# A change to a kernel

A Trainium2 kernel in raw Bass. Each change is traced through the code before it is run; then its result is given, and at the end why.

## The inputs

From the reference program:

~~~python
D_MODEL = 1024
BATCH = 1
SEQ = 256
DEPTH = 2
CHUNK = 64
N_META = 16
D_MIX = D_MODEL
D_POOL = D_MIX // 4
D_CONV = D_MIX // 4
D_RET = D_MIX - D_POOL - D_CONV
POOL_WINDOWS = (2, 4, 8, 16)
N_POOL_GROUPS = len(POOL_WINDOWS)
POOL_GROUP = D_POOL // N_POOL_GROUPS
CONV_WIDTH = 31
RET_HEADS = 4
RET_HEAD_DIM = D_RET // RET_HEADS
ROPE_BASE = 10000.0
D_FF = ((8 * D_MODEL // 3 + 63) // 64) * 64
D_IN = D_POOL + 2 * D_CONV + 4 * D_RET
DEEPNORM_ALPHA = (2.0 * DEPTH) ** 0.25
DEEPNORM_BETA = (8.0 * DEPTH) ** -0.25
LN_EPS = 1e-5
GRID_W = 64
CTX_LEN = 256
EPS = 1e-6
NEG_INF = -1e30
NA_HEADS = 8
NA_HEAD_DIM = 64
NA_WIN_ROWS = 8
NA_WIN_COLS = 16
NA_WIDTH = NA_HEADS * NA_HEAD_DIM
ML_HEADS = 4
ML_HEAD_DIM = 128
ML_WIDTH = ML_HEADS * ML_HEAD_DIM
ML_CHUNK = 128
ML_CONV = 3
ML_GATES = 4 * ML_HEADS
EVEN_IN = 3 * NA_WIDTH + 4 * ML_WIDTH + ML_GATES
EVEN_OUT = NA_WIDTH + ML_WIDTH
MLA_HEADS = 16
MLA_NOPE = 64
MLA_ROPE = 32
MLA_V = 64
MLA_Q_RANK = 256
FFN_CONV = 3
def setup_inputs(seed=0):
    out = dict(first_inputs(seed))
    for name, value in second_inputs(seed + 1).items():
        if name != "x":
            out[name + "_2"] = value
    return out
def setup_inputs(seed=0):
    import zlib
    import numpy as np
    out = dict(_drawn_inputs(seed))
    spreads = {}
    factors = {'pool_scale': 5.704,
     'conv_db': 8.0,
     'conv_ln_g': 5.882,
     'conv_ln_b': 8.0,
     'ret_gn_g': 5.728,
     'ffn_conv_b_2': 4.321,
     'ev_conv_b_2': 8.0,
     'ev_rpb_2': 8.0,
     'od_q_norm_g_2': 8.0,
     'od_kv_norm_g_2': 3.17}
    for name, (base, spread) in spreads.items():
        noise = np.random.default_rng([zlib.crc32(name.encode()), seed]).standard_normal(out[name].shape)
        drawn = base * np.exp(spread * noise) if base else spread * noise
        out[name] = jnp.asarray(drawn.astype(out[name].dtype))
    for name, factor in factors.items():
        out[name] = (out[name] * factor).astype(out[name].dtype)
    return out
~~~

## The kernel

This version passes the check below. Parts that the changes do not touch are left out, as marked.

~~~python
import math
from contextlib import ExitStack
import numpy as np
import concourse.bass as bass
from concourse import mybir
ALU = mybir.AluOpType
ACT = mybir.ActivationFunctionType
AX = mybir.AxisListType
F32 = mybir.dt.float32
F32R = mybir.dt.float32r
P = 128
D = 1024
# ... lines 13 to 28 left out
NAH, NAD = 8, 64
MLH = 4
# ... lines 31 to 35 left out
SLOTS = 4
ADA_RING = 3
POOL_STEPS = 9
# ... lines 39 to 54 left out
NA_TILES = 12
V_LNG, V_LNB, V_PS, V_DW, V_DB, V_CG, V_CB, V_GN = 0, 24, 48, 50, 112, 114, 116, 118
NV = 122
def build(nc, A, out):
    with ExitStack() as ctx:
        def sem(name):
            return ctx.enter_context(nc.semaphore(name))
        AREAS = {"S": (0, 2624), "X": (2624, 4096), "N": (6720, 8192), "G": (14912, 11968), "W": (26880, 16384),
                 "B": (43264, 9944)}
        def place(area, name, at, shape, dt=F32):
            start, words = AREAS[area]
            size = math.prod(shape)
            assert at + size <= words, (name, at, size, words)
            return nc.alloc_sbuf_tensor_at(name, [P] + list(shape), dt, offset=SBUF_START + 4 * (start + at))
# ... lines 69 to 78 left out
        VEC = small.put("VEC", [NV])
        LNIN = small.put("LNIN", [2, CT])
        ONES = small.put("ONES", [3, P])
        ADAB = small.put("ADAB", [DEPTH * 48])
        MODF = small.put("MOD", [DEPTH * 48, 2])
        MOD = MODF[:, :, :].rearrange("p (l m) g -> p l m g", l=DEPTH)
# ... lines 85 to 89 left out
        EPS6 = small.put("EPS6", [1])
# ... lines 91 to 110 left out
        GHI = place("G", "GHI", 0, [FT, L1], F32R)
        GLO = place("G", "GLO", FT * L1, [FT, L1], F32R)
        mixg = Row("G")
        QK = mixg.put("QK", [8, L1])
        SLM = place("G", "SLM", 0, [CT, L1])
# ... lines 116 to 147 left out
        STAT = low.put("STAT", [64])
# ... lines 149 to 152 left out
        SEL = low.put("SEL", [MLH * P])
        FCW = [low.put(f"FCW{n}", [FT, 2, 4]) for n in range(2)]
        ROW2 = low.put("ROW2", [P])
# ... lines 156 to 168 left out
        PR = [place("N", f"PR{n}", 512 * n, [L2]) for n in range(2)]
        PTT = [place("N", f"PTT{n}", 1024 + 512 * n, [4, P]) for n in range(2)]
# ... lines 171 to 177 left out
        G = place("G", "G", 0, [FT, L2])
        NU = place("G", "NU", 12 * L2, [19, P])
        FR = place("G", "FR", 20 * L2, [2, L2])
        GPART = place("G", "GPART", 20 * L2, [L2])
        SUMS = place("G", "SUMS", 4 * L2, [2, 2, SEQ])
        SQ = place("G", "SQ", 6 * L2, [CT, L2])
        PRE = place("G", "PRE", 14 * L2, [CT, L2])
        QH = place("G", "QH", 0, [MLAH, SEQ])
        QR = place("G", "QR", 8 * L2, [4, SEQ])
        VV = place("G", "VV", 10 * L2, [4, D])
        PR2 = [place("G", f"PRO{n}", (18 + n) * L2, [L2]) for n in range(2)]
        PTT2 = [place("G", f"PTO{n}", (20 + n) * L2, [4, P]) for n in range(2)]
        tail2 = Row("G", FT * L2)
# ... lines 191 to 195 left out
        MLG = tail2.put("MLG", [MLH])
        PERM = tail2.put("PERM", [P])
        QNG = tail2.put("QNG", [3])
        SCRATCH = 3
        GBS = place("W", "GBS", SCRATCH * 2 * D, [2, 2, L2])
        OSQ2 = place("W", "OSQ2", SCRATCH * 2 * D, [MLH, L2])
        MASK = place("W", "MASK", (SLOTS + SCRATCH) * 2 * D, [3, L2])
        HSTD = place("W", "HSTD", (SLOTS + SCRATCH) * 2 * D + 3 * L2, [L2])
        GR = SG
        PS = ctx.enter_context(nc.psum_tensor("PS", [P, 8, 512], F32))
# ... lines 206 to 208 left out
        ML_ITEMS = 4 * MLH
        NA_PARTS = NA_TILES * CT // ML_ITEMS
# ... lines 211 to 215 left out
        def hidden(k, z=None):
            if k < 3:
                return (HFH[:, k, :, :], HFL[:, k, :, :]) if z is None else (HFH[:, k, z, :], HFL[:, k, z, :])
            r = (k - 3) % CT
# ... lines 220 to 225 stand in the diff
            return {"qk": [(G[side_of(e), 16 + i, t * P:(t + 1) * P], G[side_of(e), 12 + i, 0:keys]) for e in range(2)],
                    "keys": keys, "scale": NAD ** -0.5, "v": lambda j, e: VN[:, j, (2 * i + e) * 64:(2 * i + e) * 64 + 64],
                    "out": [XB[:, t // 2, n, i, c] for n in range(2)],
                    "bias": None if t < 2 else [bias_of(2 * i + e)[:, t - 2, :, :].rearrange("p r c -> p (r c)")
                                                for e in range(2)]}
        def mla_pair(i, t):
            c = slice(t * P, (t + 1) * P)
            return {"qk": [(QH[:, h, c], KH[h // 8][:, h % 8, :]) for h in (2 * i, 2 * i + 1)],
                    "keys": L2, "scale": 96.0 ** -0.5, "v": lambda j, e: VV[:, j, (2 * i + e) * 64:(2 * i + e) * 64 + 64],
                    "out": [XB[:, 1, n, i, c] for n in range(2)], "bias": None}
        EVEN_PAIRS = [na_pair(i, t) for t in range(4) for i in range(NAH // 2)]
        ODD_PAIRS = [mla_pair(i, t) for i in range(MLAH // 2) for t in range(2)]
        DQ_AT, KPE_AT, CKV_AT, ROTATED_AT = 2, 5, 7, 16
        ROW_SET, BORDERS, HEADS_ZERO, KEY_ROPE = 1, (3, 5, 12), 6, 10
        TAB_LOADED, NU_LOADED, MASK_LOADED, BIAS_LOADED, RT_LOADED = 16 * 9, 16 * 10, 16 * 11, 16 * 13, 16 * 16
        PARTS_OUT, GATES_OUT, CUM_OUT, NF_OUT = 1, 2, 3, 4
# ... lines 242 to 249 stand in the diff
            return slice(META if q >= 4 else 0, L1)
        def in_at(e):
            return 2 * e + 1
        def y_at(m):
            return 2 * m + 2
# ... lines 255 to 261 stand in the diff
        ada_loaded = [sem(f"ada_loaded{s}") for s in range(ADA_RING)]
        ada_step, cond_loaded = sem("ada_step"), sem("cond_loaded")
        in_mean, in_centred, in_squared, in_var = sem("in_mean"), sem("in_centred"), sem("in_squared"), sem("in_var")
        half_added, half_mean, half_copied, x_shifted = (sem("half_added"), sem("half_mean"), sem("half_copied"),
                                                         sem("x_shifted"))
# ... lines 267 to 301 left out
        na_taken, na_done = sem("na_taken"), sem("na_done")
        gate_mm, gate_step, gate_act = sem("gate_mm"), sem("gate_step"), sem("gate_act")
        at_scores, at_max, at_exp, at_probs, at_turned, at_copied, at_pv, at_high, at_out = (
            sem("at_scores"), sem("at_max"), sem("at_exp"), sem("at_probs"), sem("at_turned"), sem("at_copied"),
            sem("at_pv"), sem("at_high"), sem("at_out"))
        ml_bc, ml_bcopied, ml_arg, ml_w, ml_probs, ml_scores, ml_turned, ml_copied, ml_pv, ml_out = (
            sem("ml_bc"), sem("ml_bcopied"), sem("ml_arg"), sem("ml_w"), sem("ml_probs"),
            sem("ml_scores"), sem("ml_turned"), sem("ml_copied"), sem("ml_pv"), sem("ml_out"))
        head_mm, head_step, head_act = sem("head_mm"), sem("head_step"), sem("head_act")
# ... lines 311 to 316 left out
        for n in range(UNITS1):
# ... lines 318 to 322 left out
            elif f is not None and f >= FT + DN_EARLY:
# ... lines 324 to 328 left out
        for n in range(UNITS1, UNITS):
            if EVEN0 + 8 <= n < E_WOUT:
                released.append((na_done, 2 * (n - EVEN0 - 8) + 2))
            elif E_WOUT <= n < FFN0:
                released.append((y_done[1], n - E_WOUT + 1))
            elif ODD0 - (DN_UNITS - DN_EARLY) <= n < ODD0:
                released.append((y_done[1], 8))
            elif O_UQ <= n < O_WO:
                released.append((odd_done, (2, 4, 12)[n - O_UQ]))
            elif O_WO <= n < FFN1:
                released.append((y_done[1], 8 + n - O_WO + 1))
            elif n >= UNITS - (DN_UNITS - DN_EARLY):
# ... lines 341 to 346 left out
        earlier = [max((m for m in range(n) if slot_of[m] == slot_of[n]), default=None) for n in range(UNITS)]
# ... lines 348 to 365 left out
        class Steps:
            def __init__(self, eng, s, base=0, total=None):
                self.eng, self.s, self.base, self.n, self.total = eng, s, base, 0, total
# ... lines 369 to 372 left out
            def wait(self, back=0):
                self.eng.wait_ge(self.s, self.base + (self.n - back))
# ... lines 375 to 379 left out
        def mm(pe, o, w, x, first, last):
            return pe.matmul(o, w, x, start=first, stop=last)
# ... lines 382 to 385 left out
        def _(sp):
# ... lines 387 to 404 left out
            for n in range(EVEN_UNITS):
                if E_WOUT + 3 == EVEN0 + n:
                    sp.wait_ge(head_mm, HEAD_VAR + MLH)
                load_unit(EVEN0 + n, A["even"][n, :, :])
            for i, base in ((0, FFN0), (1, FFN1)):
                for f in range(FT):
                    load_unit(base + f, A["up_c"][i * FT + f, :, :])
                for d in range(DN_UNITS):
                    load_unit(base + FT + d, A["dn_c"][i * DN_UNITS + d, :, :])
# ... lines 414 to 421 left out
        def _(pool):
            for n, v in enumerate((1.0 / D, 1.0 / 256, 1.0 / P)):
                pool.memset(ONES[:, n, :], v).then_inc(start_set, 1)
            pool.memset(ONE[:, :], 1.0).then_inc(start_set, 1)
            pool.memset(EPS5[:, :], 1e-5).then_inc(start_set, 1)
            pool.memset(EPS6[:, :], 1e-6).then_inc(start_set, 1)
# ... lines 428 to 453 left out
            def shift_x(q):
                pool.wait_ge(half_copied, q + 1)
                tk = tokens(q)
                for c in range(4):
                    pool.tensor_tensor(PL[:, 2 * c:2 * c + 2, tk], XL[:, 2 * c:2 * c + 2, tk], bc(MH[:, tk], 2),
                                       ALU.subtract).then_inc(x_shifted, 1)
# ... lines 460 to 484 left out
            def mixer(l):
                q, base = 3 * l + 1, POOL_STEPS * l
# ... lines 487 to 514 left out
            for dst, name in ((IDN[:, :], "ident"), (FCW[0][:, :, :, :], "fcw0"), (FCW[1][:, :, :, :], "fcw1"),
                              (EVW[:, :, :], "evw"), (WG[:, :], "wg"), (SEL[0:4, :], "sel"),
                              (GBIAS[:, :], "gate_b"), (MLG[:, :], "ml_g"), (IDN8[:, :], "ident8")):
                pool.dma_start(dst, A[name]).then_inc(tab_loaded, 16)
            pool.memset(ROW2[:, :], 1.0).then_inc(pool2_step, 1)
# ... lines 520 to 535 left out
            for n in range(2):
                pool.dma_start(BIASES[n][:, :, :, :, :], A["bias"][:, 4 * n:4 * n + 4, :, :, :]).then_inc(tab_loaded, 16)
# ... lines 538 to 540 left out
            pool.wait_ge(at_out, len(EVEN_PAIRS))
# ... lines 542 to 554 left out
            pool.wait_ge(at_out, len(EVEN_PAIRS) + len(ODD_PAIRS))
# ... lines 556 to 558 left out
        def _(pe):
# ... lines 560 to 562 left out
            def three(o, n, b, hi, lo, first, last):
                wh, wl = block_of(n, b)
                mm(pe, o, wh, hi, first, False)
                mm(pe, o, wh, lo, False, False)
                return mm(pe, o, wl, hi, False, last)
# ... lines 568 to 571 left out
            def keep_busy(n, bank):
                for _ in range(n):
                    mm(pe, PS[:, bank, 0:2 * P], ONES[:, 0, :], ONES[:, 0:2, :].rearrange("p a b -> p (a b)"), True, True)
# ... lines 575 to 613 left out
            def norm_stats(q, sl):
# ... lines 615 to 620 left out
                mm(pe, PS[:, 5, tk], ONES[:, 0, :], PL[:, 7, tk], False, True).then_inc(ln_mean, 1)
                pe.wait_ge(tile_squared, 8 * q + 8)
                mm(pe, PS[:, 6, tk], ONES[:, 0, :], sl[:, 7, tk], False, True).then_inc(ln_power, 1)
# ... lines 624 to 679 left out
            def mixer(l):
# ... lines 681 to 736 left out
                for t in range(2):
                    last = mm(pe, PS[:, 0, 0:L1], ONES[:, 1, :], ACC[:, t, :], t == 0, t == 1)
# ... lines 739 to 742 left out
                for t in range(2):
                    last = mm(pe, PS[:, 1, 0:L1], ONES[:, 1, :], CSG[:, t, :], t == 0, t == 1)
# ... lines 745 to 757 left out
                for h in range(RH):
                    last = mm(pe, PS[32 * h:32 * h + 32, 4, 0:L1], ONES[:, 2, 0:32], OSQ[:, h, :], True, True)
# ... lines 760 to 769 left out
                def out_blocks(k, tiles):
                    pe.wait_ge(y_low, 8 * l + k + 1)
                    hi, lo = mixed(k)
                    for j in tiles:
                        n = u0 + MIX_OUT0 + j // 2
                        last = three(PS[:, j, tk], n, (j % 2) * CT + k, hi, lo, k == 0,
# ... lines 776 to 793 left out
                for z in range(2, 4):
                    pe.wait_ge(gn_y, 4 * l + 2 * z - 2)
                    pe.wait_ge(w1_split, u0 + MIX_OUT0 + z + 1)
                    for j in range(2):
                        for k in range(CT):
                            hi, lo = mixed(k)
                            last = three(PS[:, 2 * z + j, tk], u0 + MIX_OUT0 + z, j * CT + k, hi, lo, k == 0,
# ... lines 801 to 810 left out
            def in_stat(e, z, bank):
                for c in range(4):
                    pe.wait_ge(in_sq[z], 4 * e + c + 1)
                    for k in (2 * c, 2 * c + 1):
                        sq = SQC[:, k, :] if e == 0 and z == 0 else SQ[:, k, HALF[z]]
                        last = mm(pe, PS[:, bank, 0:SEQ], ONES[:, 0, :], sq, k == 0, k == CT - 1)
                last.then_inc(norm_power[z], 1)
            def post_stat(m, z, bank):
                pe.wait_ge(y_taken[z], 4 * m + 4)
                for a in range(2):
                    last = mm(pe, PS[:, bank, 0:SEQ], ONES[:, 0, :], SUMS[:, z, a, :], a == 0, a == 1)
# ... lines 822 to 925 left out
            def na_part(first, count):
                for p in range(first, min(first + count, NA_TILES * CT)):
                    i, k = p // CT, p % CT
                    n, j = EVEN0 + 8 + i // 2, i % 2
                    if k == 0:
# ... lines 931 to 934 left out
                        else:
                            pe.wait_ge(na_taken, i - 1)
# ... lines 937 to 942 left out
            def mlstm():
# ... lines 944 to 949 left out
                def score(n):
# ... lines 951 to 953 left out
                    mm(pe, PS[:, 4 + n % 2, 0:ML_KEYS[t] * P], G[:, h, t * P:(t + 1) * P],
                       G[:, 4 + h, 0:ML_KEYS[t] * P], True, True).then_inc(ml_scores, 1)
                def turn(n):
# ... lines 957 to 959 left out
                    for j in range(ML_KEYS[n % 4]):
                        last = pe.transpose(PS[:, 6, j * P:(j + 1) * P], PR[n % 2][:, j * P:(j + 1) * P], IDN[:, :])
                    last.then_inc(ml_turned, 1)
                def values(n):
                    h, t = n // 4, n % 4
                    pe.wait_ge(ml_copied, n + 1)
                    if t == 0 and h >= 1:
                        pe.wait_ge(ml_out, h)
                    for j in range(ML_KEYS[t]):
                        last = mm(pe, PS[:, 7, t * P:(t + 1) * P], VM[:, j, h * P:(h + 1) * P], PTT[n % 2][:, j, :],
# ... lines 970 to 976 left out
                for n in range(ML_ITEMS):
# ... lines 978 to 982 left out
                        values(n - 1)
                    if n % 4 == 0 and n // 4 + 1 < MLH:
                        broadcast(n // 4 + 1)
                values(ML_ITEMS - 1)
# ... lines 987 to 1016 stand in the diff
                    outs = [PS[:, banks[(2 * p + e) % len(banks)], :] for e in range(2)]
                    for e, (a, b) in enumerate(it["qk"]):
                        last = mm(pe, outs[e][:, 0:it["keys"]], a, b, True, it["bias"] is None)
                        if it["bias"] is None:
                            last.then_inc(at_scores, 1)
                    if it["bias"] is not None:
                        pe.wait_ge(tab_loaded, BIAS_LOADED)
                        for e in range(2):
                            mm(pe, outs[e][:, CTX:L2], IDN8[:, :], it["bias"][e], False, True).then_inc(at_scores, 1)
                def turn(p):
                    for e in range(2):
                        n = 2 * (base + p) + e
                        pe.wait_ge(at_probs, n + 1)
                        if n >= 2:
                            pe.wait_ge(at_copied, n - 1)
                        for j in range(pairs[p]["keys"] // P):
                            last = pe.transpose(PS[:, 4 + e, j * P:(j + 1) * P], probs[e][:, j * P:(j + 1) * P], IDN[:, :])
                        last.then_inc(at_turned, 1)
                def values(p):
                    it, b = pairs[p], base + p
                    pe.wait_ge(at_copied, 2 * b + 2)
                    if b >= 2:
                        pe.wait_ge(at_out, b - 1)
# ... lines 1040 to 1046 stand in the diff
                for p in range(len(pairs)):
                    if p + 1 < len(pairs):
                        scores(p + 1)
                    turn(p)
                    if p >= 1:
                        values(p - 1)
                    between(2 * p)
                    between(2 * p + 1)
                values(len(pairs) - 1)
            def even_output():
                pe.wait_ge(at_out, len(EVEN_PAIRS))
                pe.wait_ge(head_step, HEAD_LOW[3])
# ... lines 1059 to 1071 left out
            def ffn_both():
# ... lines 1073 to 1083 left out
                def block_k(d, kk, tiles):
                    n, k = FFN0 + FT + d, 2 * d + kk
                    hi, lo = hidden(k)
                    for j in tiles:
                        last = three(two(PS[:, j, :]), n, kk * CT + j, hi, lo, k == 0, k == FT - 1)
# ... lines 1089 to 1110 left out
            def odd_inputs():
# ... lines 1112 to 1129 left out
                def query_power():
                    pe.wait_ge(odd_taken, 1)
                    pe.wait_ge(norm_std[0], y_at(1))
                    for t in range(2):
                        last = mm(pe, PS[:, 2, 0:SEQ], ONES[:, 1, :], DQSQ[:, t, :], t == 0, t == 1)
# ... lines 1135 to 1145 left out
                for n in range(4):
# ... lines 1147 to 1156 left out
                    if n == 0:
                        pe.wait_ge(odd_taken, 2)
                        pe.wait_ge(norm_std[1], in_at(2))
                        mm(pe, PS[:, 3, :], ONES[:, 2, :], CKSQ[:, :], True, True).then_inc(odd_mm, 1)
# ... lines 1161 to 1186 left out
            def odd_output():
                pe.wait_ge(at_out, len(EVEN_PAIRS) + len(ODD_PAIRS))
# ... lines 1189 to 1195 left out
            def ffn_latent():
# ... lines 1197 to 1220 left out
                for d in range(DN_EARLY):
                    split(FFN1 + FT + d)
                    pe.wait_ge(hid_low, FT + 2 * d + 2)
                    for part in ((0, 1, 2, 3, 4, 5), (6,), (7,)) if d == 0 else (range(CT),):
                        if d == 0:
                            pe.wait_ge(conv_taken, conv_at(1, part[-1] + 14))
                        for kk in range(2):
                            k = 2 * d + kk
                            hi, lo = hidden(k, 1)
                            for j in part:
                                last = three(PS[:, j, 0:SEQ], FFN1 + FT + d, kk * CT + j, hi, lo, k == 0, False)
# ... lines 1232 to 1235 left out
                for j in range(CT):
                    for d in range(DN_EARLY, DN_UNITS):
                        for kk in range(2):
                            hi, lo = hidden(2 * d + kk, 1)
                            last = three(PS[:, j, 0:SEQ], FFN1 + FT + d, kk * CT + j, hi, lo, False, 2 * d + kk == FT - 1)
                    if j % 2:
                        last.then_inc(y_done[1], 1)
                post_stat(3, 1, 0)
# ... lines 1244 to 1250 stand in the diff
            attend(ODD_PAIRS, len(EVEN_PAIRS), PR2, PTT2, (0, 1, 2, 3))
            odd_output()
            ffn_latent()
        @block.scalar
        def _(act):
# ... lines 1256 to 1258 left out
            def high(n):
# ... lines 1260 to 1267 left out
                act.copy(WHI1[:, s, 0:w], RAW[:, s, 0:w]).then_inc(w1_high, 1)
            def norm_out(e, gain, bias):
                tk = tokens(e - 1)
                for k in range(CT):
                    if k < 2 or k % 2 == 0:
                        act.wait_ge(ln_scaled, 5 * e + (k + 1 if k < 2 else k // 2 + 2))
                    if e < 6:
                        act.activation(XHI1[:, k, tk], PL[:, k, tk], ACT.Identity, scale=gain(k), bias=bias(k))\
                            .then_inc(x1_high, 1)
                    act.activation(XL[:, k, tk] if e < 6 else X[:, k, CTX:L2],
                                   PL[:, k, tk], ACT.Identity, scale=gain(k),
                                   bias=bias(k)).then_inc(ln_out, 1)
            def input_norm():
# ... lines 1281 to 1285 left out
                act.activation(RSTD[:, 0:L1], PS[:, 5, 0:L1], ACT.Sqrt, bias=EPS5[:, 0:1]).then_inc(ln_std, 1)
# ... lines 1287 to 1295 left out
            def norm(q):
# ... lines 1297 to 1301 left out
                act.activation(RSTD[:, tk], VAR[:, tk], ACT.Sqrt, bias=EPSH[:, 0:1]).then_inc(ln_std, 1)
# ... lines 1303 to 1305 left out
            def copy_half(q):
                tk = tokens(q)
                act.wait_ge(half_mean, q + 1)
                act.copy(MH[:, tk], PS[:, 6, tk]).then_inc(half_copied, 1)
            def ffn1(l, b):
# ... lines 1311 to 1320 left out
                def gate_high(f):
                    act.wait_ge(gated, FT * i + f + 1)
                    r = rows_of(f)
                    act.copy(GHI[r, f, tk], SG[r, f % 2, tk]).then_inc(g_high, 1)
# ... lines 1325 to 1354 left out
            def mixer(l):
# ... lines 1356 to 1360 left out
                def copy_values(z):
# ... lines 1362 to 1375 left out
                    for t in range(3):
                        w = P if t < 2 else META
                        for h in range(2):
                            o = V1[0:w, t, 256 * z + P * h:256 * z + P * h + P]
                            last = act.activation(o, o, ACT.Identity, bias=VS[0:w, z, t, h:h + 1])
                    last.then_inc(v_centred, 1)
                def place_rotated(n):
                    act.wait_ge(rot_sum, 4 * l + n + 1)
                    for h in range(2):
                        for a in range(2):
                            last = act.copy(QK[64 * a:64 * a + 64, 2 * n + h, :], T1[64 * h:64 * h + 64, a, :])
                    last.then_inc(rotated, 1)
                def copy_head(h):
                    act.wait_ge(ret_out, 4 * l + h + 1)
                    act.copy(OT[:, h, :], PS[:, 7, 0:L1])
# ... lines 1391 to 1413 left out
                act.copy(XP[:, :, 16:16 + L1], PS[:, 0:2, 0:L1]).then_inc(xp_copied, 1)
# ... lines 1415 to 1422 left out
                act.activation(CSTD[:, :], PS[:, 1, 0:L1], ACT.Sqrt, bias=EPS5[:, 0:1]).then_inc(cv_std, 1)
# ... lines 1424 to 1430 left out
                for t in range(2):
                    act.activation(CY[:, t, :], ACC[:, t, :], ACT.Silu, scale=VEC[:, V_CG + t:V_CG + t + 1],
                                   bias=VEC[:, V_CB + t:V_CB + t + 1]).then_inc(cv_silu, 1)
# ... lines 1434 to 1436 left out
                act.activation(GSTD[:, :], PS[:, 4, 0:L1], ACT.Sqrt, bias=EPS5[:, 0:1]).then_inc(gn_std, 1)
                act.wait_ge(pw_done, l + 1)
                for t in range(2):
                    act.copy(XHI1[:, 2 + t, :], PS[:, t, 0:L1]).then_inc(y_high, 1)
                for h in range(RH):
                    act.wait_ge(gn_y, 4 * l + h + 1)
                    act.copy(XHI1[:, 4 + h, :], GS[:, h, :]).then_inc(y_high, 1)
# ... lines 1444 to 1466 left out
            def in_root(e, z, bank):
                act.wait_ge(norm_power[z], in_at(e))
                act.activation(rst(z), PS[:, bank, 0:SEQ], ACT.Sqrt, bias=EPS6[:, 0:1]).then_inc(norm_std[z], 1)
            def in_hi(e, z):
                for k in range(CT):
                    act.wait_ge(in_scaled[z], CT * e + k + 1)
                    act.activation(XB[:, z, 0, k, :], PRE[:, k, HALF[z]], ACT.Identity,
                                   bias=MOD[:, e // 2, 24 * (e % 2) + k, z:z + 1]).then_inc(in_high[z], 1)
# ... lines 1475 to 1480 left out
            def y_root(m, z, bank):
                act.wait_ge(norm_power[z], y_at(m))
                act.activation(rst(z), PS[:, bank, 0:SEQ], ACT.Sqrt, bias=EPS6[:, 0:1]).then_inc(norm_std[z], 1)
# ... lines 1484 to 1487 left out
            def taps(c, n, banks, vec):
# ... lines 1489 to 1492 left out
                for a in range(2):
                    act.copy(cb[:, a, :, 1:257], two(PS[:, banks + a, :]))
                for a in range(2):
                    last = act.activation(ac[:, a, :, :], two(PS[:, banks + a, :]), ACT.Identity, scale=vec(a, 1),
                                          bias=vec(a, 3))
                last.then_inc(conv_taken, 1)
            def taps_latent(c, n, src, vec):
# ... lines 1500 to 1503 left out
                act.copy(cb[:, :, 1, 1:257], src)
                for a in range(2):
                    last = act.activation(ac[:, a, 1, :], src[:, a, :], ACT.Identity, scale=vec(a, 1), bias=vec(a, 3))
# ... lines 1507 to 1511 left out
            def head_silu(j):
                act.wait_ge(tap_side, j + 1)
                for a in range(2):
                    last = act.activation(two(G[:, 2 * j + a, :]), AC[j % 2][:, a, :, :], ACT.Silu)
# ... lines 1516 to 1522 left out
            def hidden_high(i, k):
                act.wait_ge(conv_free, 4 + FT * i + k + 1)
                base = (FFN0, FFN1)[i]
                if k >= 3:
                    act.wait_ge(*released[base + (FT - 1 if k < 3 + CT else FT + (k - CT) // 2)])
                if i == 0:
                    act.copy(hidden(k)[0], two(G[:, k, :])).then_inc(hid_high, 1)
                else:
                    act.copy(hidden(k, 1)[0], G[:, k, HALF[1]]).then_inc(hid_high, 1)
            def even_inputs():
# ... lines 1533 to 1553 left out
                for n in range(2):
                    act.wait_ge(*released[EVEN0 + 4 + n])
                    act.activation(G[:, 8 + 2 * n:10 + 2 * n, :], PS[:, 2 * n:2 * n + 2, :], ACT.Sigmoid)\
# ... lines 1557 to 1562 left out
                act.activation(GE[:, :, :], GE[:, :, :], ACT.Ln, bias=1.0).then_inc(gate_act, 1)
                for n in range(2):
                    act.wait_ge(*released[EVEN0 + 6 + n])
                    act.copy(VM[:, :, 256 * n:256 * n + 256],
# ... lines 1567 to 1569 left out
            def mlstm():
                def copy_rows(h):
                    act.wait_ge(ml_bc, h + 1)
                    for d in range(2):
                        last = act.copy(GBS[:, h % 2, d, :], PS[:, 2 + d, :])
                    last.then_inc(ml_bcopied, 1)
                def copy_turned(n):
# ... lines 1577 to 1580 left out
                    act.copy(PTT[n % 2][:, 0:nk, :], PS[:, 6, 0:nk * P].rearrange("p (a b) -> p a b", a=nk))\
                        .then_inc(ml_copied, 1)
                def na_take(i):
                    act.wait_ge(na_done, i + 1)
                    src = PS[:, i % 2, :]
                    if i < 8:
                        last = act.copy(G[:, 12 + i, :], src)
                    else:
                        n, j = i // 2 - 4, i % 2
                        last = act.copy(VN[:, 2 * j:2 * j + 2, 256 * n:256 * n + 256],
                                        src.rearrange("p (b c) -> p b c", b=2))
                    last.then_inc(na_taken, 1)
                copy_rows(0)
                for n in range(ML_ITEMS):
                    act.wait_ge(ml_arg, n + 1)
                    c = 16 * (n % 2)
                    for d in range(2):
                        a, z = (P * j for j in ML_SEEN[n % 4][d])
                        q = TMS[n % 2][:, d, a:z]
                        act.activation(q, q, ACT.Exp, bias=STAT[:, c + 18 + d:c + 19 + d])
# ... lines 1601 to 1603 left out
                    if n % 4 == 1 and n // 4 + 1 < MLH:
                        copy_rows(n // 4 + 1)
                    for i in range(NA_TILES):
# ... lines 1607 to 1609 left out
                        high(EVEN0 + 10 + ML_UNITS_AT.index(n))
                copy_turned(ML_ITEMS - 1)
            def head_norm(n):
                if n - 2 in MEAN_AT:
# ... lines 1614 to 1623 stand in the diff
                    h = SPREAD_AT.index(n - 2)
                    act.wait_ge(head_step, HEAD_Y[h])
                    act.copy(XB[:, :, 0, 4 + h, :], two(G[:, 8 + h, :])).then_inc(head_act, 1)
            def softmax(pairs, base, probs, turned, banks, between):
                def weights(p):
                    w = pairs[p]["keys"]
                    for e in range(2):
                        n = 2 * (base + p) + e
                        act.wait_ge(at_max, n + 1)
                        if p >= 1:
                            act.wait_ge(at_turned, n - 1)
                        act.activation(probs[e][:, 0:w], PS[:, banks[(2 * p + e) % len(banks)], 0:w], ACT.Exp,
                                       bias=STAT[:, 4 + e:5 + e], scale=pairs[p]["scale"],
                                       accum_out=STAT[:, 8 + e:9 + e]).then_inc(at_exp, 1)
                def copy_turned(p):
                    nk = pairs[p]["keys"] // P
                    for e in range(2):
                        act.wait_ge(at_turned, 2 * (base + p) + e + 1)
                        if base + p >= 1:
                            act.wait_ge(at_pv, base + p)
                        act.copy(turned[e][:, 0:nk, :], PS[:, 4 + e, 0:nk * P].rearrange("p (a b) -> p a b", a=nk))\
                            .then_inc(at_copied, 1)
# ... lines 1646 to 1652 stand in the diff
                        copy_turned(p - 1)
                    if p >= 2:
                        place_high(p - 2)
                    between(2 * p)
                    between(2 * p + 1)
                copy_turned(len(pairs) - 1)
                place_high(len(pairs) - 2)
                place_high(len(pairs) - 1)
            def even_output():
# ... lines 1662 to 1706 left out
            def odd_inputs():
                act.wait_ge(*released[O_DQ])
                act.copy(DQ[:, :, :], pair_of(6))
                act.activation(DQSQ[:, :, :], pair_of(6), ACT.Square).then_inc(odd_taken, 1)
                act.wait_ge(odd_mm, OD_DQ)
                act.activation(DQSTD[:, :], PS[:, 2, 0:SEQ], ACT.Sqrt, bias=EPS6[:, 0:1]).then_inc(odd_std, 1)
                act.wait_ge(*released[O_DKV])
                act.copy(CKV[:, :], PS[:, 4, :])
                act.copy(KPE[:, :], PS[:, 5, :])
                act.activation(CKSQ[:, :], PS[:, 4, :], ACT.Square).then_inc(odd_taken, 1)
                act.wait_ge(odd_mm, OD_CK)
                act.activation(CKSTD[:, :], PS[:, 3, :], ACT.Sqrt, bias=EPS6[:, 0:1]).then_inc(odd_std, 1)
                act.wait_ge(pool2_step, HEADS_ZERO)
                for n in range(4):
                    b = (6, 0, 4, 6)[n]
                    act.wait_ge(odd_done, n + 1)
                    act.copy(QR[:, n, :], PS[:, b + 1, 0:SEQ])
                    for odd in range(2):
                        q = slice(64 * odd, 64 * odd + 64)
                        last = act.copy(QH[q, 4 * n + odd:4 * n + 4:2, :], PS[q, b, :].rearrange("p (a b) -> p a b", a=2))
                    last.then_inc(odd_taken, 1)
                high(O_WO)
                for n in range(8):
                    b = (4, 2, 6)[n % 3]
                    act.wait_ge(odd_done, 4 + n + 1)
                    if n < 4:
                        for odd in range(2):
                            q = slice(64 * odd, 64 * odd + 64)
                            h = 4 * n % 8 + odd
                            last = act.copy(KH[n // 2][q, h:h + 3:2, :], PS[q, b:b + 2, :])
                    else:
                        last = act.copy(VV[:, n - 4, :].rearrange("p (a b) -> p a b", a=2), PS[:, b:b + 2, :])
# ... lines 1739 to 1768 left out
                for u in range(4):
                    y_square(3, 1, u, PS[:, 2 * u:2 * u + 2, 0:SEQ])
                y_root(3, 1, 0)
            even_inputs()
# ... lines 1773 to 1779 stand in the diff
            softmax(ODD_PAIRS, len(EVEN_PAIRS), PR2, PTT2, (0, 1, 2, 3), lambda n: None)
            high(O_WO + 3)
            odd_output()
            ffn_latent()
        @block.vector
        def _(v):
            v.memset(MODF[:, :, :], 0.0).then_inc(start_set, 1)
            def rest(n):
# ... lines 1788 to 1792 left out
                v.tensor_tensor(WLO1[:, s, 0:w], RAW[:, s, 0:w], WHI1[:, s, 0:w].bitcast(F32), ALU.subtract)\
# ... lines 1794 to 1827 left out
            def low_tile(e, k):
                v.wait_ge(ln_out, 8 * e + k + 1)
                tk = tokens(e - 1)
                v.tensor_tensor(XLO1[:, k, tk], XL[:, k, tk], XHI1[:, k, tk].bitcast(F32), ALU.subtract)\
# ... lines 1832 to 1837 left out
            def input_norm():
                v.wait_ge(in_mean, 1)
                for c in range(4):
                    v.tensor_tensor(pair(c, slice(0, L1)), pair(c, slice(0, L1)), bc(PS[:, 4, 0:L1], 2), ALU.subtract).then_inc(in_centred, 1)
# ... lines 1842 to 1879 left out
            def norm(q, last=lambda: None):
                e = q + 1
                tk = tokens(q)
                def centre(c):
                    v.tensor_tensor(pair(c, tk), pair(c, tk), bc(PS[:, 5, tk], 2), ALU.subtract).then_inc(ln_centred, 1)
# ... lines 1885 to 1889 left out
                v.tensor_tensor(VAR[:, tk], PS[:, 6, tk], DSQ[:, tk], ALU.subtract).then_inc(ln_var, 1)
# ... lines 1891 to 1904 left out
            def ffn1(l, b):
# ... lines 1906 to 1913 left out
                def gate_low(f):
# ... lines 1915 to 1917 left out
                    v.tensor_tensor(o, SG[r, f % 2, tk], GHI[r, f, tk].bitcast(F32), ALU.subtract)\
# ... lines 1919 to 1943 left out
            def mixer(l):
# ... lines 1945 to 1979 left out
                def shift(c):
# ... lines 1981 to 1983 left out
                    v.tensor_tensor(pair(c, tk), XL[:, 2 * c:2 * c + 2, tk], bc(MH[:, tk], 2), ALU.subtract)\
                        .then_inc(x_shifted, 1)
                def pool_windows():
# ... lines 1987 to 1991 left out
                    for j in range(4):
                        w = 1 << j
                        lo = 2 * w - 1
                        t = slice(0, 2) if j < 2 else slice(1, 2)
                        st.link(v.tensor_tensor(PT_[j][:, t, lo:n], src[:, t, lo:n], src[:, t, lo - w:n - w], ALU.add))
# ... lines 1997 to 2002 left out
                    st.did(v.tensor_tensor(PM[:, :, :], WN[:, :, :], XP[:, :, 16:n], ALU.subtract))
# ... lines 2004 to 2042 left out
                v.tensor_tensor(ACC[:, :, :], ACC[:, :, :], bc(PS[:, 0, 0:L1], 2), ALU.subtract).then_inc(cv_centred, 1)
# ... lines 2044 to 2051 left out
                for t in range(2):
                    v.wait_ge(y_high, 8 * l + t + 1)
                    v.scalar_tensor_tensor(YPL[:, t, :], PS[:, t, 0:L1], VEC[:, V_PS + t:V_PS + t + 1],
                                           YPH[:, t, :].bitcast(F32), ALU.mult, ALU.subtract).then_inc(y_low, 1)
# ... lines 2056 to 2060 left out
                for t in range(2):
                    v.wait_ge(y_high, 8 * l + 3 + t)
                    v.tensor_tensor(XLO1[:, 2 + t, :], PS[:, t, 0:L1], XHI1[:, 2 + t, :].bitcast(F32), ALU.subtract)\
# ... lines 2064 to 2068 left out
                for h in range(RH + 1):
# ... lines 2070 to 2073 left out
                    if h >= 1:
                        v.wait_ge(y_high, 8 * l + 4 + h)
                        v.tensor_tensor(XLO1[:, 3 + h, :], GS[:, h - 1, :], XHI1[:, 3 + h, :].bitcast(F32),
                                        ALU.subtract).then_inc(y_low, 1)
# ... lines 2078 to 2093 left out
            def in_tiles(e, z):
# ... lines 2095 to 2099 left out
                for k in range(CT + 2):
# ... lines 2101 to 2103 left out
                    if k >= 2:
                        j = k - 2
                        v.wait_ge(in_high[z], CT * e + j + 1)
                        v.scalar_tensor_tensor(XB[:, z, 1, j, :], PRE[:, j, HALF[z]], MOD[:, l, 24 * w + j, z:z + 1],
                                               XB[:, z, 0, j, :].bitcast(F32), ALU.add, ALU.subtract)\
# ... lines 2109 to 2153 left out
            def product(i, f, z=None):
                c = 4 + FT * i + f
                v.wait_ge(tap_silu, FT * i + f + 1)
                if z is None:
                    v.tensor_tensor(two(G[:, f, :]), AC[c % 2][:, 0, :, :], two(SG[:, c % 2, :]), ALU.mult)\
                        .then_inc(conv_free, 1)
                else:
                    v.tensor_tensor(G[:, f, HALF[z]], AC[c % 2][:, 0, z, :], SG[:, c % 2, HALF[z]], ALU.mult)\
                        .then_inc(conv_free, 1)
            def hidden_low(i, k):
                v.wait_ge(hid_high, FT * i + k + 1)
                if i == 0:
                    hi, lo = hidden(k)
                    v.tensor_tensor(lo, two(G[:, k, :]), hi.bitcast(F32), ALU.subtract).then_inc(hid_low, 1)
                else:
                    hi, lo = hidden(k, 1)
                    v.tensor_tensor(lo, G[:, k, HALF[1]], hi.bitcast(F32), ALU.subtract).then_inc(hid_low, 1)
            def even_inputs():
# ... lines 2172 to 2203 left out
                v.tensor_tensor(LS[:, :, :], LS[:, :, :], GE[:, :, :], ALU.subtract).then_inc(gate_step, 1)
# ... lines 2205 to 2212 left out
            def mlstm():
                def args(n):
# ... lines 2215 to 2228 left out
                    v.tensor_tensor(STAT[:, c + 20:c + 22], NF[:, :, t, h], STAT[:, c + 16:c + 18], ALU.subtract)\
                        .then_inc(ml_arg, 1)
                def weigh(n):
                    c, w = 16 * (n % 2), ML_KEYS[n % 4] * P
                    tm, q = TMS[n % 2], PR[n % 2][:, 0:w]
# ... lines 2234 to 2251 left out
                def gate(h):
                    v.wait_ge(ml_pv, 4 * h + 4)
                    v.tensor_tensor(G[:, 8 + h, :], G[:, 8 + h, :], PS[:, 7, :], ALU.mult).then_inc(ml_out, 1)
# ... lines 2255 to 2262 left out
                    if n in ML_UNITS_AT:
                        rest(EVEN0 + 10 + ML_UNITS_AT.index(n))
                gate(MLH - 1)
            def head_norm(n):
# ... lines 2267 to 2277 stand in the diff
                    v.wait_ge(head_act, HEAD_STD + h + 1)
                    v.tensor_tensor(XB[:, :, 1, 4 + h, :], two(G[:, 8 + h, :]), XB[:, :, 0, 4 + h, :].bitcast(F32),
                                    ALU.subtract).then_inc(head_step, 1)
            def attend(pairs, base, probs, banks, between):
                def top(p):
                    w = pairs[p]["keys"]
                    for e in range(2):
                        v.wait_ge(at_scores, 2 * (base + p) + e + 1)
                        src = PS[:, banks[(2 * p + e) % len(banks)], 0:w]
                        vs.link(v.tensor_reduce(STAT[:, e:e + 1], src, AX.X, ALU.max))
                        v.tensor_scalar(STAT[:, 4 + e:5 + e], STAT[:, e:e + 1], -pairs[p]["scale"], None, ALU.mult)\
                            .then_inc(at_max, 1)
                def norm(p):
                    for e in range(2):
                        v.wait_ge(at_exp, 2 * (base + p) + e + 1)
                        vs.link(v.reciprocal(STAT[:, 12 + e:13 + e], STAT[:, 8 + e:9 + e]))
                        q = probs[e][:, 0:pairs[p]["keys"]]
                        v.tensor_scalar(q, q, STAT[:, 12 + e:13 + e], None, ALU.mult).then_inc(at_probs, 1)
                def place(p):
# ... lines 2297 to 2303 stand in the diff
                    if p + 1 < len(pairs):
                        top(p + 1)
                    if p >= 2:
                        place(p - 2)
                    between(2 * p)
                    between(2 * p + 1)
                for p in range(len(pairs) - 2, len(pairs)):
                    place(p)
            def even_output():
                rest(E_WOUT + 2)
                rest(E_WOUT + 3)
# ... lines 2315 to 2397 left out
            def ffn_latent():
# ... lines 2399 to 2410 left out
                    if d < DN_UNITS - 3:
                        rest(FFN1 + FT + d + 3)
                for u in range(4):
                    y_take(3, 1, u, PS[:, 2 * u:2 * u + 2, 0:SEQ])
# ... lines 2415 to 2421 stand in the diff
            attend(ODD_PAIRS, len(EVEN_PAIRS), PR2, (0, 1, 2, 3), lambda n: None)
            rest(O_WO + 3)
            odd_output()
            ffn_latent()
# ... lines 2426 to 2449 left out
def shape_tables():
# ... lines 2451 to 2479 left out
    sel = np.zeros((MLH, MLH, P))
    for h in range(MLH):
        sel[h, h] = 1.0
    t["sel"] = sel.reshape(MLH, MLH * P)
# ... lines 2484 to 2492 left out
def lay_out(i):
# ... lines 2494 to 2550 left out
    a["bias"] = b.transpose(1, 2, 0, 3, 4)
# ... lines 2552 to 2574 left out
~~~

## The check

Each version is built for the chip and then run in the instruction-level simulator with its race detector on. The run must end, and the outputs must be finite and agree with the reference within bounds. A version can fail by a data race, a semaphore race, a deadlock, NaN or inf, wrong values, a read of memory that it has not written, or a refusal by the build. The simulator fills memory that was never written with NaN and refuses most reads of bytes that still belong to an earlier tile.

## Change 1, to the kernel above

~~~diff
--- before.py
+++ after.py
@@ -220,6 +220,8 @@
             return ((XB[:, :, 0, r, :], XB[:, :, 1, r, :]) if z is None else (XB[:, z, 0, r, :], XB[:, z, 1, r, :]))
         def side_of(e):
             return slice(64 * e, 64 * e + 64)
+        def values_of(b):
+            return PS[:, 6, P * (b % 2):P * (b % 2) + P] if b < len(EVEN_PAIRS) else PS[:, 6 + b % 2, 0:P]
         def na_pair(i, t):
             keys = CTX if t < 2 else L2
             c = slice(P * (t % 2), P * (t % 2) + P)
@@ -242,8 +244,8 @@
         PARTS_COPIED, GATES_ABS, LS_MIN, LS_DONE, CUM_COPIED, ROWS_COPIED, NF_COPIED = 1, 4, 5, 6, 7, 8, 9
         GATES_EXP, GATES_LN = 1, 2
         HEAD_VAR, HEAD_LN, HEAD_STD = 5, 5, 6
-        HEAD_SHIFT = 10
-        MEAN_AT, SPREAD_AT = (0, 1, 3, 4), (11, 12, 14, 15)
+        HEAD_SHIFT = 2
+        MEAN_AT, VAR_AT, LN_AT, EXP_AT, SPREAD_AT = (0, 3, 6, 9), 13, 14, 15, (16, 19, 22, 25)
         OG_TAKEN, VM_TAKEN = 6, 8
         OD_DQ, OD_CK, OD_KPE, OD_QR = 1, 2, 3, 4
         def tokens(q):
@@ -255,7 +257,7 @@
         def conv_at(i, f):
             return 8 + FT * i + f + 1
         HEAD_CENTRED = (1, 2, 3, 4)
-        HEAD_Y, HEAD_LOW = (5, 6, 8, 10), (7, 9, 11, 12)
+        HEAD_Y, HEAD_LOW = (5, 7, 9, 11), (6, 8, 10, 12)
         w1_loaded = [sem(f"w1_loaded{s}") for s in range(SLOTS)]
         w1_high, w1_split, unit1_done, tile_out = sem("w1_high"), sem("w1_split"), sem("unit1_done"), sem("tile_out")
         silu1_done, gated, g_high, g_low = sem("silu1_done"), sem("gated"), sem("g_high"), sem("g_low")
@@ -987,30 +989,30 @@
             def head_norm(n):
                 if n in MEAN_AT:
                     h = MEAN_AT.index(n)
-                    if h < 2:
-                        pe.wait_ge(na_taken, NA_TILES)
-                    else:
-                        pe.wait_ge(head_step, HEAD_CENTRED[h - 2])
-                    pe.wait_ge(ml_out, h + 1)
-                    mm(pe, PS[:, h % 2, :], ONES[:, 2, :], G[:, 8 + h, :], True, True).then_inc(head_mm, 1)
-                elif n == 8:
+                    pe.wait_ge(ml_out, MLH)
+                    if h:
+                        pe.wait_ge(head_step, HEAD_CENTRED[h - 1])
+                    mm(pe, PS[:, 7, :], ONES[:, 2, :], G[:, 8 + h, :], True, True).then_inc(head_mm, 1)
+                elif n == VAR_AT:
                     pe.wait_ge(head_step, HEAD_CENTRED[3])
                     pe.wait_ge(pool2_step, ROW_SET)
                     for h in range(MLH):
                         pe.wait_ge(head_act, h + 1)
-                        last = mm(pe, PS[32 * h:32 * h + 32, 0, :], ONES[:, 2, 0:32], OSQ2[:, h, :], True, True)
+                        last = mm(pe, PS[32 * h:32 * h + 32, 7, :], ONES[:, 2, 0:32], OSQ2[:, h, :], True, True)
                     last.then_inc(head_mm, 1)
                 elif n in SPREAD_AT:
                     h = SPREAD_AT.index(n)
                     pe.wait_ge(head_act, HEAD_STD)
-                    if h >= 2:
-                        pe.wait_ge(head_step, HEAD_Y[h - 2])
-                    mm(pe, PS[:, (h + 1) % 2, :], ROW2[32 * h:32 * h + 1, :], HSTD[32 * h:32 * h + 1, :], True, True)\
+                    if h:
+                        pe.wait_ge(head_step, HEAD_Y[h - 1])
+                    mm(pe, PS[:, 7, :], ROW2[32 * h:32 * h + 1, :], HSTD[32 * h:32 * h + 1, :], True, True)\
                         .then_inc(head_mm, 1)
             def attend(pairs, base, probs, turned, banks, between=lambda n: None):
                 at_once = len(banks) // 2
                 def scores(p):
                     it = pairs[p]
+                    if base == 0 and p == 1:
+                        pe.wait_ge(na_taken, NA_TILES)
                     if p >= at_once:
                         pe.wait_ge(at_max, 2 * (base + p - at_once) + 2)
                         pe.wait_ge(at_exp, 2 * (base + p - at_once) + 2)
@@ -1040,7 +1042,7 @@
                     nk = it["keys"] // P
                     for j in range(nk):
                         for e in range(2):
-                            last = mm(pe, PS[side_of(e), 6 + b % 2, 0:P], it["v"](j, e), turned[e][:, j, :], j == 0,
+                            last = mm(pe, values_of(b)[side_of(e), :], it["v"](j, e), turned[e][:, j, :], j == 0,
                                       j == nk - 1)
                     last.then_inc(at_pv, 1)
                 scores(0)
@@ -1244,7 +1246,7 @@
             even_inputs()
             mlstm()
             pe.wait_ge(na_taken, NA_TILES)
-            attend(EVEN_PAIRS, 0, PR, PTT, (2, 3), lambda n: head_norm(n - HEAD_SHIFT))
+            attend(EVEN_PAIRS, 0, PR, PTT, (2, 3, 0, 1), lambda n: head_norm(n - HEAD_SHIFT))
             even_output()
             ffn_both()
             odd_inputs()
@@ -1614,10 +1616,10 @@
                     h = MEAN_AT.index(n - 2)
                     act.wait_ge(head_step, HEAD_CENTRED[h])
                     act.activation(OSQ2[:, h, :], G[:, 8 + h, :], ACT.Square).then_inc(head_act, 1)
-                if n == 9:
+                if n == LN_AT:
                     act.wait_ge(head_mm, HEAD_VAR)
-                    act.activation(HSTD[:, :], PS[:, 0, :], ACT.Ln, bias=EPS6[:, 0:1]).then_inc(head_act, 1)
-                if n == 10:
+                    act.activation(HSTD[:, :], PS[:, 7, :], ACT.Ln, bias=EPS6[:, 0:1]).then_inc(head_act, 1)
+                if n == EXP_AT:
                     act.wait_ge(head_act, HEAD_LN)
                     act.activation(HSTD[:, :], HSTD[:, :], ACT.Exp, scale=-0.5).then_inc(head_act, 1)
                 if n - 2 in SPREAD_AT:
@@ -1646,7 +1648,7 @@
                 def place_high(p):
                     b = base + p
                     act.wait_ge(at_pv, b + 1)
-                    act.copy(pairs[p]["out"][0], PS[:, 6 + b % 2, 0:P]).then_inc(at_high, 1)
+                    act.copy(pairs[p]["out"][0], values_of(b)).then_inc(at_high, 1)
                 for p in range(len(pairs)):
                     weights(p)
                     if p >= 1:
@@ -1773,7 +1775,7 @@
             mlstm()
             act.wait_ge(ml_turned, ML_ITEMS)
             act.wait_ge(ml_pv, ML_ITEMS)
-            softmax(EVEN_PAIRS, 0, PR, PTT, (2, 3), lambda n: head_norm(n - HEAD_SHIFT))
+            softmax(EVEN_PAIRS, 0, PR, PTT, (2, 3, 0, 1), lambda n: head_norm(n - HEAD_SHIFT))
             even_output()
             ffn_both()
             odd_inputs()
@@ -2267,11 +2269,11 @@
                 if n - 1 in MEAN_AT:
                     h = MEAN_AT.index(n - 1)
                     v.wait_ge(head_mm, h + 1)
-                    v.tensor_tensor(G[:, 8 + h, :], G[:, 8 + h, :], PS[:, h % 2, :], ALU.subtract).then_inc(head_step, 1)
+                    v.tensor_tensor(G[:, 8 + h, :], G[:, 8 + h, :], PS[:, 7, :], ALU.subtract).then_inc(head_step, 1)
                 if n - 1 in SPREAD_AT:
                     h = SPREAD_AT.index(n - 1)
                     v.wait_ge(head_mm, HEAD_VAR + h + 1)
-                    v.scalar_tensor_tensor(G[:, 8 + h, :], G[:, 8 + h, :], MLG[:, h:h + 1], PS[:, (h + 1) % 2, :],
+                    v.scalar_tensor_tensor(G[:, 8 + h, :], G[:, 8 + h, :], MLG[:, h:h + 1], PS[:, 7, :],
                                            ALU.mult, ALU.mult).then_inc(head_step, 1)
                 if n - 3 in SPREAD_AT:
                     h = SPREAD_AT.index(n - 3)
@@ -2297,7 +2299,7 @@
                     b = base + p
                     v.wait_ge(at_high, b + 1)
                     hi, lo = pairs[p]["out"]
-                    v.tensor_tensor(lo, PS[:, 6 + b % 2, 0:P], hi.bitcast(F32), ALU.subtract).then_inc(at_out, 1)
+                    v.tensor_tensor(lo, values_of(b), hi.bitcast(F32), ALU.subtract).then_inc(at_out, 1)
                 top(0)
                 for p in range(len(pairs)):
                     norm(p)
@@ -2415,7 +2417,7 @@
                 post(3, 1)
             even_inputs()
             mlstm()
-            attend(EVEN_PAIRS, 0, PR, (2, 3), lambda n: head_norm(n - HEAD_SHIFT))
+            attend(EVEN_PAIRS, 0, PR, (2, 3, 0, 1), lambda n: head_norm(n - HEAD_SHIFT))
             even_output()
             ffn_both()
             odd_inputs()
~~~

### Trace

1. The diff, in order.
- `values_of(b)` is new: for b < 16 it is bank 6, columns 0:128 or 128:256 by parity; for b ≥ 16 it is bank 6 or 7.
- `HEAD_SHIFT` goes from 10 to 2; `MEAN_AT` = (0,3,6,9), `VAR_AT` = 13, `LN_AT` = 14, `EXP_AT` = 15, `SPREAD_AT` = (16,19,22,25).
- `HEAD_Y` = (5,7,9,11) and `HEAD_LOW` = (6,8,10,12) renumber `head_step`.
- PE `head_norm`: all products go to bank 7, with new waits on `ml_out` and `head_step`.
- PE `scores`: a wait on `na_taken` at p = 1.
- PE `values`: the output is `values_of(b)[side_of(e), :]`.
- The even attention's score banks become (2,3,0,1) on PE, ACT and DVE.
- ACT: `Ln` reads bank 7; `place_high` reads `values_of(b)`.
- DVE: centring and scaling read bank 7; `place` reads `values_of(b)`.

2. Head-norm schedule. `between` gets n = 0..31 (16 pairs), so the head index runs −2..29. The last use is DVE's `n - 3 in SPREAD_AT` at 28, which fits.

3. `head_step` counts. DVE centres at indices 1, 4, 7, 10 (values 1 to 4). Scaling is at 17, 20, 23, 26 and the low part at 19, 22, 25, 28. The order is Y0=5, L0=6, Y1=7, L1=8, Y2=9, L2=10, Y3=11, L3=12, exactly the new tuples.

4. `head_mm` and `head_act` counts. Means give 1 to 4, variance 5, spreads 6 to 9, so `HEAD_VAR + h + 1` = 6..9 holds. ACT gives four squares, Ln 5, Exp 6, then high copies 7 to 10. `HEAD_STD` = 6 and DVE's `HEAD_STD + h + 1` match.

5. Is bank 7 reused before its reader is done? Mean 0 waits `ml_out >= MLH`, so `gate(3)` has finished reading bank 7. Mean h waits `HEAD_CENTRED[h - 1]`, the previous DVE read. Variance waits `HEAD_CENTRED[3]`. Spread 0 waits `HEAD_STD`, which follows Ln's read; spread h waits `HEAD_Y[h - 1]`. Every writer of bank 7 in this phase follows its last reader, and even values no longer use that bank. The four variance products fill quadrants 0 to 3, so Ln reads no unwritten row.

6. Can these waits deadlock? PE mean 1 is at index 3 (n = 5, p = 2) and needs DVE's index 1 (n = 3, p = 1). Variance is at p = 7 and needs ACT's index 11 (p = 6) and DVE's index 10 (p = 6). Ln at p = 8 needs PE p = 7. Spread 0 at p = 9 needs Exp at ACT p = 8. Spread 1 at p = 10 needs DVE's index 17 (n = 19, p = 9), and DVE reaches it after `top(10)`, whose scores PE issues at the start of p = 9. No cycle appears.

7. Four score banks. `at_once` becomes 2. `scores(2)` returns to banks 2, 3 and waits `at_max >= 2` and `at_exp >= 2`, so pair 0 is consumed. `scores(1)` uses banks 0, 1, last read by `na_take`; `pe.wait_ge(na_taken, NA_TILES)` stands before `attend` and again at p = 1. Does `top(p + 1)` overwrite `STAT[:, 4 + e]` under ACT's exp? DVE's `norm(p)` first waits `at_exp` for both e of pair p. No.

8. Accumulation in shared bank 6. The Trainium skill states that a matmul with `first_mm` clears written-bits across the whole 2 KiB bank on the quadrants it writes. PE finishes pair b−1's group before starting pair b's, and the two sides e occupy different quadrants. No open group loses its bits, and finished data is untouched. Values stay right in that respect.

9. Bank 6 between pairs. Formerly pairs b and b−1 lay in banks 6 and 7. Now both are in bank 6. What orders PE's `values(b)` against the readers of pair b−1? PE waits `pe.wait_ge(at_copied, 2 * b + 2)` and `pe.wait_ge(at_out, b - 1)`. The second covers pairs 0 to b−2 only, which protects the same half of the bank and not the other half.

10. Run b = 5.
- ACT at p = 6 issues `weights(6)`, `copy_turned(5)` (`at_copied` reaches 12), then `place_high(4)`, which reads bank 6 columns 0:128 after `at_pv >= 5`.
- PE at p = 6 issues `scores(7)`, `turn(6)`, `values(5)`, writing bank 6 columns 128:256 once `at_copied >= 12` and `at_out >= 4`. Neither requires `at_high` or `at_out` of pair 4.
- DVE at p = 6 runs `norm(6)`, `top(7)`, then `place(4)`, reading bank 6 columns 0:128 after `at_high >= 5`.
`turn(6)` waits for `at_probs` from `norm(6)` and for `at_copied` up to 12, not for `place_high(4)` or `place(4)`.

11. Could another chain order them? `at_copied = 12` precedes `place_high(4)` in ACT's own program. `at_probs` for pair 6 precedes `place(4)` in DVE's. `scores(7)` waits only on pair 5's exp and max. The `between` waits come after `values(5)` on PE, and those of p = 5 precede `place(4)` on DVE. So nothing orders them, and the two can coincide in practice: DVE does two 512-column reductions in `top(7)` before `place(4)`, while PE does eight transposes and starts `values(5)`.

12. First trip: b = 1 has no `at_out` wait at all, and `values(1)` at PE p = 2 is unordered with `place_high(0)` and `place(0)` at p = 2. The last trip is similar: `values(15)` waits `at_out >= 14`, while pair 14's readers come after the loops on ACT and DVE. The pattern holds throughout the even attention.

13. Is touching different columns enough? The Trainium skill says PSUM must be guarded by bank × quadrant, not address: a TensorE write and a ScalarE or VectorE read of one bank × quadrant collide even on disjoint columns, with a hardware error and wrong reads. Both accesses here cover all four quadrants, so separate column halves do not help.

14. Odd attention: b = 16 and up alternates banks 6 and 7, so `at_out >= b - 1` protects each bank as intended. The slices are legal PSUM access patterns, and no SBUF allocation changes.

15. Weighing. Counts, bank 7 and score banks close. The one fault is bank 6: PE writes pair b while ACT and DVE read pair b−1 with no semaphore between them, first possible at b = 1. The bytes are disjoint, so a detector that compared only bytes would not see it. The forecast is a data race in the form of a PSUM bank conflict.

Verdict before the run: it fails with a data race (chance of passing: 24 in 100).

### Result

The version failed with a data race.

~~~text
PsumBankConflict: PSUM bank conflict (core 0): PE WRITE(PS) and the earlier Activation READ(PS) both use PSUM bank 6, partitions 0-31, and nothing orders them: the earlier instruction is Activation instruction #827 and engine PE is only synchronized with Activation instructions through #826.
Prior Instruction I-17955 : ACT TensorCopy wait:S[at_pv]>=1 out=[dt.float32r@XB_113_set:[[8192, 128], [1, 128]]] in=[dt.float32@PS_set+3072:[[4096, 128], [1, 128]]]  update:S[at_high]++1
Current Instruction I-10970 :  PE Matmult wait:S[at_copied]>=4 out=[dt.float32@PS_set+3200:[[4096, 64], [1, 128]]] in=[dt.float32@PTT0_140_set:[[512, 128], [1, 128]], dt.float32@VN_144_set+128:[[2048, 128], [1, 64]]] start_tensor_calc=True stop_tensor_calc=False tile_size=(128, 64) tile_position=(0, 0) 
~~~

## Trying a fix

Steps 9 to 12 found it. The message is the b = 1 case: PE's write at +3200 answers only `at_copied` >= 4, while Activation's `place_high(0)`, #827, reads +3072 of bank 6. `values(b)` must wait for `at_out` of pair b−1 while even pairs share a bank.

~~~diff
--- before.py
+++ after.py
@@ -1038,6 +1038,6 @@
                     it, b = pairs[p], base + p
                     pe.wait_ge(at_copied, 2 * b + 2)
-                    if b >= 2:
-                        pe.wait_ge(at_out, b - 1)
+                    if b >= 1:
+                        pe.wait_ge(at_out, b if b < len(EVEN_PAIRS) else b - 1)
                     nk = it["keys"] // P
                     for j in range(nk):
~~~

`at_out` reaching b follows `place(b - 1)`, which follows `place_high(b - 1)`, so both readers precede the write; later reads follow through `at_pv`. The new risk is deadlock. At p = b + 1 DVE needs only `scores(b + 2)`, issued before the wait, and ACT needs `turn(b)` and `values(b - 1)`, issued one trip earlier. `values(15)` needs pair 14, placed after the loops without it. A hidden fault in the moved head norm remains possible. Chance of passing: 87 in 100.

The patched version passed the check.

The run confirms that the longer `at_out` wait cures the bank 6 conflict and that no deadlock follows; the patched version was not run on a chip. Given up is the overlap of an even pair's value products with the previous pair's readers. The forecast's "DVE needs only `scores(b + 2)`" is false: `norm(b + 1)` also waits for `at_exp`, and `place(b - 1)` for `at_high`.

## Why change 1 failed

The deciding rule, from the Trainium skill's PSUM page and matched by the message, is to guard by bank × quadrant. Before the change, `PS[:, 6 + b % 2, 0:P]` kept neighbouring pairs in different banks, so a wait to `b - 1` sufficed. That page measured TensorE-write and ScalarE-read pairs raising `PSUM_COLLISION` with wrong reads, so an overlap on a chip could do the same. This kernel on a chip: not run.

The trace in hindsight. Steps 9 to 13 decided it; step 12 named the pair that the run reported. One detail of step 11 is false: pairs 6 and 7 have t = 1, so their `keys` is `CTX`, 256 columns; `top(7)` reduces 256 columns, not 512, and `turn(6)` does four transposes, not eight. The missing order does not rest on these figures.

The reason in step 14 also fails at b = 16: pair 15 now lies in bank 6 too and `at_out >= 15` does not cover it, but the `pe.wait_ge(at_out, len(EVEN_PAIRS))` in `even_output` does.

One gap: the trace did not ask about two readers. In the failing version `place(0)` on DVE and `place_high(1)` on ACT could also read bank 6 together, and two reads of one bank × quadrant by different engines collide as well, so "The one fault" in step 15 leaves this one out. In the patched version `values(1)` waits for `place(0)`, and `place_high(1)` waits for `values(1)`, so these are ordered too.

The result shows that between two engines in PSUM the checker judges by bank and partitions, not by columns. The patched version keeps the bank 7 schedule of change 1.

To carry over. When a change moves alternating PSUM outputs from two banks into column halves of one bank, recount the reuse wait: it must cover the immediately preceding item's readers on every engine, because disjoint columns do not separate engines within a bank × quadrant.
